# A change to a kernel

A Trainium2 kernel in raw Bass for eight cores. Each change is traced through the code before it is run; then its result is given, and at the end why.

## The inputs

From the reference program:

~~~python
D_MODEL = 1024
BATCH = 8
SEQ = 4096
DEPTH = 4
CHUNK = 64
MEM_TOKENS = 256
N_EVEN = (DEPTH + 1) // 2
N_ODD = DEPTH // 2
HGRN_HEADS = 4
HGRN_DK = 128
HGRN_DV = 128
HGRN_KEY = HGRN_HEADS * HGRN_DK
HGRN_VAL = HGRN_HEADS * HGRN_DV
SSD_HEADS = 8
SSD_HEADDIM = 64
SSD_DINNER = SSD_HEADS * SSD_HEADDIM
SSD_GROUPS = 2
SSD_STATE = 128
SSD_CONV = 4
SSD_CONV_CH = SSD_DINNER + 2 * SSD_GROUPS * SSD_STATE
AB_SPLIT_SIZES = (HGRN_KEY, HGRN_KEY, HGRN_VAL, HGRN_VAL, SSD_DINNER, SSD_CONV_CH, SSD_HEADS)
AB_IN = sum(AB_SPLIT_SIZES)
AB_OUT = HGRN_VAL + SSD_DINNER
CONF_KERNEL = 31
XATTN_HEADS = 4
XATTN_HD = D_MODEL // XATTN_HEADS
D_FF = 4 * D_MODEL
EPS = 1e-6
kernel_name = "hybrid_hgrn2_ssd_conformer_trunk"
def setup_inputs(seed: int = 0) -> dict:
    key = jax.random.key(seed)
    ks = iter(jax.random.split(key, 64))
    f32 = jnp.float32
    def nrm(shape, scale):
        return jax.random.normal(next(ks), shape, f32) * scale
    def gain(shape):
        return 1.0 + 0.02 * jax.random.normal(next(ks), shape, f32)
    D = D_MODEL
    dt0 = jnp.exp(jax.random.uniform(next(ks), (N_EVEN, SSD_HEADS), f32) * (jnp.log(0.1) - jnp.log(0.001)) + jnp.log(0.001))
    return {
        "x": nrm((BATCH, SEQ, D), 1.0),
        "mem": nrm((BATCH, MEM_TOKENS, D), 1.0),
        "mem_norm_w": gain((D,)),
        "norm_mix_w": gain((DEPTH, D)),
        "ab_w_in": nrm((N_EVEN, D, AB_IN), D ** -0.5),
        "hgrn_lb_logits": nrm((N_EVEN, HGRN_KEY), 0.5),
        "hgrn_out_norm_w": gain((N_EVEN, HGRN_VAL)),
        "ssd_conv_w": nrm((N_EVEN, SSD_CONV, SSD_CONV_CH), SSD_CONV ** -0.5),
        "ssd_conv_b": nrm((N_EVEN, SSD_CONV_CH), 0.02),
        "ssd_dt_bias": dt0 + jnp.log(-jnp.expm1(-dt0)),
        "ssd_a_log": jnp.log(jax.random.uniform(next(ks), (N_EVEN, SSD_HEADS), f32, 1.0, 16.0)),
        "ssd_d": gain((N_EVEN, SSD_HEADS)),
        "ssd_norm_w": gain((N_EVEN, SSD_DINNER)),
        "ab_w_out": nrm((N_EVEN, AB_OUT, D), AB_OUT ** -0.5),
        "cv_w_pw1": nrm((N_ODD, D, 2 * D), D ** -0.5),
        "cv_b_pw1": nrm((N_ODD, 2 * D), 0.02),
        "cv_w_dw": nrm((N_ODD, CONF_KERNEL, D), CONF_KERNEL ** -0.5),
        "cv_b_dw": nrm((N_ODD, D), 0.02),
        "cv_ln_w": gain((N_ODD, D)),
        "cv_ln_b": nrm((N_ODD, D), 0.02),
        "cv_w_pw2": nrm((N_ODD, D, D), D ** -0.5),
        "cv_b_pw2": nrm((N_ODD, D), 0.02),
        "norm_xattn_w": gain((DEPTH, D)),
        "xattn_wq": nrm((DEPTH, D, D), D ** -0.5),
        "xattn_wk": nrm((DEPTH, D, D), D ** -0.5),
        "xattn_wv": nrm((DEPTH, D, D), D ** -0.5),
        "xattn_wo": nrm((DEPTH, D, D), D ** -0.5),
        "norm_mlp_w": gain((DEPTH, D)),
        "mlp_w1": nrm((DEPTH, D, D_FF), D ** -0.5),
        "mlp_w2": nrm((DEPTH, D_FF, D), D_FF ** -0.5),
        "final_norm_w": gain((D,)),
    }
~~~

## The kernel

This version passes the check below. Parts that the changes do not touch are left out, as marked.

~~~python
import numpy as np
import concourse.bass as bass
import concourse.mybir as mybir
from concourse.bass_utils import run_bass_kernel_spmd
F32 = mybir.dt.float32
BF16 = mybir.dt.bfloat16
ALU = mybir.AluOpType
AF = mybir.ActivationFunctionType
ENGS = ("pe", "act", "dve", "pool", "sp")
D = 1024
T = 4096
TB = 512
NST = T // TB
KC = 8
MEM = 256
DFF = 4096
EPS = 1e-6
AB_IN = 3592
NTA, NTC, NQT, NRW, NYD, NSET, NSZ = 2, 1, 1, 2, 2, 2, 1
NXB, NVT, NPT, NMB = 1, 1, 1, 1
NBIAS, NAC = 100.0, 1
CBIAS = 0.0
VRK = "y"
RESERVE = 3
PRIO, PSC = 0, 29
UH = 30
UW = UH + T
RW = TB + 28
class Op:
    __slots__ = ("eng", "idx", "fn", "deps", "dma_waits", "signal", "val", "dma_sem")
    def __init__(self, eng, idx, fn):
        self.eng = eng
        self.idx = idx
        self.fn = fn
        self.deps = {}
        self.dma_waits = {}
        self.signal = False
        self.val = 0
        self.dma_sem = None
class VBank:
    def __init__(self, prog, key, kind):
        self.prog, self.key, self.kind = prog, key, kind
        self.phys = None
        prog.vbs[key] = self
    @property
    def ap(self):
        return self.prog.banks[0 if self.phys is None else self.phys]
    def __getitem__(self, i):
        return self.ap[i]
    def rearrange(self, *a, **k):
        return self.ap.rearrange(*a, **k)
class Prog:
# ... lines 53 to 83 left out
    def _bufname(k):
        return k[0] if isinstance(k, tuple) else k
    def _record(self, op, tok, reads, writes, after=()):
# ... lines 87 to 89 left out
        def add(t):
            if t is None:
                return
            if t[0] == "c":
# ... lines 94 to 157 left out
    DEF_W = {"pe": 256, "act": 384, "dve": 384, "pool": 512, "sp": 0}
    def op(self, eng, fn, reads=(), writes=(), w=None):
        writes = list(writes) + [k for k in reads if k in self.vbs and k not in writes]
        self.pending.append(("c", eng, None, fn, tuple(reads), tuple(writes), w, False, self._after(writes), self.bias))
        if self.read_hook is not None:
            self.read_hook(reads)
    def dma(self, eng, semname, fn, reads=(), writes=(), w=None, is_out=False, n=1):
        self.pending.append(("d", eng, (semname, n), fn, tuple(reads), tuple(writes), w, is_out, self._after(writes), self.bias))
    def vbank(self, kind):
        self.nvb += 1
        return VBank(self, ("vb", self.nvb), (self.stage, kind))
    def _after(self, writes):
        out = set()
        for k in writes:
            nm = self._bufname(k)
            if nm in self.olds and k not in self.begun:
                self.begun.add(k)
                out |= self.olds[nm]
        return out
    class _Fake:
        def __init__(self):
            self.call = None
        def __getattr__(self, name):
            def f(*a, **k):
                self.call = (name, a, k)
                return self
            return f
    @staticmethod
    def _fsize(ap):
        n = 1
        for d in ap.shape[1:]:
            n *= d
        return n
    ACT_CLS = None
    def _probe(self, fn):
        fk = Prog._Fake()
        fn(fk)
        return fk.call
    @staticmethod
    def _act_class(call):
        if call[0] != "activation":
            return None
        f = call[2].get("func")
        if f in (AF.Exp, AF.Ln):
            return "E"
        if f in (AF.Silu, AF.Tanh):
            return "U"
        if f == AF.Sigmoid:
            return "S"
        return None
# ... lines 208 to 231 left out
        sb = all(not x.tensor.name.startswith("ps") for x in srcs)
# ... lines 233 to 247 left out
    def _dense(aps):
        return all(x.ap[-1][0] == 1 for x in aps)
# ... lines 250 to 269 left out
    LAT = 0.2
    DMA_FIXED = 1.9
    DMA_RATE = 300e3
# ... lines 273 to 328 left out
        def lat(i):
            return self.DMA_FIXED + durs[i][1] / self.DMA_RATE if recs[i][0] == "d" else durs[i][1]
# ... lines 331 to 361 left out
        def bank_for(i):
            kd = self.vbs[head[i]].kind
            if not bank_free or turn[kd][-1] != i:
                return None
            if held[kd] > 0:
                reserve = sum(1 for x, c in kind_left.items() if x != kd and x[0] <= kd[0] and c > 0 and held[x] == 0)
                if len(bank_free) - min(reserve, RESERVE) < 1:
                    return None
            return min(bank_free, key=lambda x: (bank_free[x], x))
# ... lines 371 to 463 left out
    def _op_now(self, eng, fn, reads=(), writes=(), after=()):
        o = Op(eng, len(self.ops[eng]), fn)
        self.ops[eng].append(o)
        tok = ("c", eng, o.idx)
        self._record(o, tok, reads, writes, after)
        return tok
    def _dma_now(self, eng, semname, fn, reads=(), writes=(), after=()):
        semname, count = semname
        if semname not in self.dma_sems:
            self.dma_sems[semname] = [self.nc.alloc_semaphore("d_" + semname), 0]
# ... lines 474 to 482 left out
    def final_wait(self, eng, toks):
        self.flush()
        o = Op(eng, len(self.ops[eng]), None)
        self.ops[eng].append(o)
        for t in toks:
            if t[0] == "c":
                if o.deps.get(t[1], -1) < t[2]:
                    o.deps[t[1]] = t[2]
                    self.ops[t[1]][t[2]].signal = True
            else:
                if o.dma_waits.get(t[1], 0) < t[2]:
                    o.dma_waits[t[1]] = t[2]
    def emit(self):
        nc = self.nc
        for e in ENGS:
            if self.ops[e]:
                self.esem[e] = nc.alloc_semaphore("e_" + e)
# ... lines 500 to 534 left out
    def __init__(self, nc, P, base, size):
        self.nc, self.P = nc, P
        self.base, self.size = base, size
        self.live = []
        self.freed = []
        self.uid = 0
        self.peak_top = 0
    def alloc(self, name, shape, dtype):
        self.uid += 1
        nm = f"{name}_{self.uid}"
        esz = 4 if dtype == F32 else 2
        n = 1
        for s in shape[1:]:
            n *= s
        nbytes = (n * esz + 63) // 64 * 64
        off = 0
        for _, lo, ln in sorted(self.live, key=lambda x: x[1]):
            if lo - off >= nbytes:
                break
            off = max(off, lo + ln)
        assert off + nbytes <= self.size, f"SBUF arena overflow: {name} {off + nbytes} {self.size}"
        h = self.nc.alloc_sbuf_tensor_at(nm, list(shape), dtype, offset=self.base + off)
        olds = {x for x, lo, ln in self.freed if lo < off + nbytes and off < lo + ln}
        if olds:
            self.P.olds[nm] = olds
        self.live.append((nm, off, nbytes))
        self.peak_top = max(self.peak_top, sum(x[2] for x in self.live))
        return nm, h.ap()
    def mark(self):
        return [x[0] for x in self.live]
    def free(self, names):
        names = set(names)
        self.freed += [x for x in self.live if x[0] in names]
        self.live = [x for x in self.live if x[0] not in names]
    def release(self, mark, keep=()):
        keep = set(mark) | set(keep)
        self.free([x[0] for x in self.live if x[0] not in keep])
def _cols(v):
    v = np.asarray(v, np.float32)
    return np.ascontiguousarray(v.reshape(-1, 128).T)
def _rep(v):
    v = np.asarray(v, np.float32).reshape(1, -1)
    return np.ascontiguousarray(np.repeat(v, 128, axis=0))
# ... lines 578 to 582 left out
    def add(name, arr):
        off[name] = (cur[0], arr.shape[1])
        cols.append(arr)
        cur[0] += arr.shape[1]
# ... lines 587 to 615 left out
    return np.ascontiguousarray(np.concatenate(cols, axis=1)), off
def struct_consts():
    p = np.arange(128)[:, None]
    j = np.arange(128)[None, :]
    ident = (p == j).astype(np.float32)
    tri = (p <= j).astype(np.float32)
    scanmask = np.ones((128, 512), np.float32)
    scanmask[:, ::64] = 0.0
    ones = np.ones((128, 128), np.float32)
    id32 = (p % 32 == np.arange(32)[None, :]).astype(np.float32)
    pmask = ((p <= j) & (p // 64 == j // 64)).astype(np.float32)
    arr = np.concatenate([ident, tri, scanmask, ones, id32, pmask], axis=1)
    off = {"ident": (0, 128), "tri": (128, 128), "scanmask": (256, 512), "ones": (768, 128), "id32": (896, 32), "pmask": (928, 128)}
    return np.ascontiguousarray(arr), off
WEIGHT_NAMES = ["ab_w_in", "ab_w_out", "cv_w_pw1", "cv_w_pw2", "xattn_wq", "xattn_wk", "xattn_wv",
                "xattn_wo", "mlp_w1", "mlp_w2"]
WEIGHT_SHAPES = {"ab_w_in": [2, 1024, 3592], "ab_w_out": [2, 1024, 1024], "cv_w_pw1": [2, 1024, 2048],
# ... lines 633 to 635 left out
class Builder:
    def __init__(self, nc, coff, soff, ncc, nsc):
        self.nc = nc
        self.P = Prog(nc)
        P = self.P
        self.coff, self.soff = coff, soff
        self.xT = nc.dram_tensor("xT", [D, T], F32, kind="ExternalInput").ap()
        self.memT = nc.dram_tensor("memT", [D, MEM], F32, kind="ExternalInput").ap()
        self.cst_d = nc.dram_tensor("consts", [128, ncc], F32, kind="ExternalInput").ap()
        self.sct_d = nc.dram_tensor("sconsts", [128, nsc], F32, kind="ExternalInput").ap()
        self.W = {n: nc.dram_tensor(n, WEIGHT_SHAPES[n], F32, kind="ExternalInput").ap() for n in WEIGHT_NAMES}
        self.yT = nc.dram_tensor("yT", [D, T], F32, kind="ExternalOutput").ap()
        self.ud = nc.dram_tensor("uconv", [D, UW], BF16, kind="Internal").ap()
        self.scr = [nc.dram_tensor(f"scr{i}", [D, T], F32, kind="Internal").ap() for i in range(2)]
        total = nc.sbuf_bytes_remaining
        nsm = coff["_nsmall"][0]
        self.cst = nc.alloc_sbuf_tensor("cst", [128, nsm], F32).ap()
        self.sct = nc.alloc_sbuf_tensor("sct", [128, nsc], F32).ap()
        self.ones_bf = nc.alloc_sbuf_tensor("ones_bf", [128, 128], BF16).ap()
        self.ident_bf = nc.alloc_sbuf_tensor("ident_bf", [128, 128], BF16).ap()
        self.dv = nc.alloc_sbuf_tensor("derived", [128, 64], F32).ap()
        probe = nc.alloc_sbuf_tensor("arena_probe", [128, 16], F32)
        self.arena_base = nc.lookup_mloc(probe).addr + 64
        self.A = Arena(nc, P, self.arena_base, nc.SBUF_PARTITION_SIZE_BYTES - self.arena_base)
        self.banks = [nc.alloc_psum_tensor(f"ps{i}", [128, 512], F32).ap() for i in range(8)]
        P.banks = self.banks
# ... lines 662 to 666 left out
        P.read_hook = self._on_reads
# ... lines 668 to 671 left out
        P.op("dve", lambda e: e.tensor_copy(out=self.ident_bf, in_=self.S("ident")), reads=["sct"], writes=["ident_bf"])
    def C(self, name, lo=0, n=None):
        o, w = self.coff[name]
        if n is None:
            n = w - lo
        return self.cst[:, o + lo:o + lo + n]
    def S(self, name):
        o, w = self.soff[name]
        return self.sct[:, o:o + w]
    def bank(self):
        i = self.bank_i
        self.bank_i = (i + 1) % 5
        return ("ps", i), self.banks[i]
    def _on_reads(self, reads):
        for k in reads:
            if k in self.busy:
                self.busy[k] -= 1
                if self.busy[k] <= 0:
                    del self.busy[k]
    def gbank(self, n_reads=1):
        for d in range(8):
            i = (self.g_i + d) % 8
            if ("ps", i) not in self.busy:
                self.g_i = (i + 1) % 8
                self.busy[("ps", i)] = n_reads
                return ("ps", i), self.banks[i]
        raise RuntimeError("no free PSUM bank")
    def load_w(self, name, wd, kchunks, ncols, colblk=512, c0=0, defer=False):
        nm, w = self.A.alloc(name, [128, kchunks, ncols], BF16)
        src = wd.rearrange("(k p) n -> p k n", p=128)
        nblk = (ncols + colblk - 1) // colblk
        nk = (kchunks + 7) // 8
        def keys(col_lo, col_hi, k=None):
            bl = range(col_lo // colblk, (col_hi - 1) // colblk + 1)
            if k is None:
                return [(nm, b, kk) for b in bl for kk in range(nk)]
            return [(nm, b, k // 8) for b in bl]
        def issue():
            self._issue_w(nm, w, src, kchunks, ncols, colblk, c0, nblk)
        if defer:
            return w, keys, issue
        issue()
        return w, keys
    def _issue_w(self, nm, w, src, kchunks, ncols, colblk, c0, nblk):
        for b in range(nblk):
            lo = b * colblk
            hi = min(ncols, lo + colblk)
            kstep = max(1, min(kchunks, 8))
            for k0 in range(0, kchunks, kstep):
                self.wsem = (self.wsem + 1) % 8
                self.P.dma("pool", f"w{self.wsem}",
                           lambda e, lo=lo, hi=hi, k0=k0, kstep=kstep: e.dma_start(
                               out=w[:, k0:k0 + kstep, lo:hi], in_=src[:, k0:k0 + kstep, c0 + lo:c0 + hi]),
                           writes=[(nm, b, k0 // kstep)])
    def rms_rstd(self, x, xkey, n, sq, sqn, rstd, rstdn, ncols=TB, bankfn=None):
        P = self.P
        kb, ps = bankfn(1)
        P.bias = NBIAS
        for c in range(n):
            j = c % 2
            P.op("act", lambda e, c=c, j=j: e.activation(out=sq[:, j, 0:ncols], in_=x[:, c, 0:ncols], func=AF.Square),
                 reads=[xkey(c) if callable(xkey) else xkey], writes=[(sqn, j)])
            P.op("pe", lambda e, c=c, j=j: e.matmul(ps[:, 0:ncols], self.ones_bf, sq[:, j, 0:ncols], start=(c == 0), stop=(c == n - 1)),
                 reads=[(sqn, j), "ones_bf"], writes=[kb])
        P.op("act", lambda e: e.activation(out=rstd[:, 0:ncols], in_=ps[:, 0:ncols], func=AF.Ln, scale=1.0 / (n * 128), bias=EPS),
             reads=[kb], writes=[rstdn])
        P.op("act", lambda e: e.activation(out=rstd[:, 0:ncols], in_=rstd[:, 0:ncols], func=AF.Exp, scale=-0.5),
             reads=[rstdn], writes=[rstdn])
        P.bias = 0.0
    def make_h(self, x, xkey, gain, rstd, rstdn, hT, hTn, ncols=TB):
        self.P.bias = NBIAS
        for c in range(KC):
            self.P.op("dve", lambda e, c=c: e.scalar_tensor_tensor(
                out=hT[:, c, 0:ncols], in0=x[:, c, 0:ncols], scalar=gain[:, c:c + 1], in1=rstd[:, 0:ncols],
                op0=ALU.mult, op1=ALU.mult), reads=[xkey, rstdn, "cst"], writes=[(hTn, c)])
        self.P.bias = 0.0
    def proj(self, ps, kb, w, wkeys, col, hT, hTn, ncols=TB, m=128):
        for k in range(KC):
            self.P.op("pe", lambda e, k=k: e.matmul(ps[0:m, 0:ncols], w[:, k, col:col + m], hT[:, k, 0:ncols],
                                                     start=(k == 0), stop=(k == KC - 1)),
                      reads=wkeys(col, col + m) + [(hTn, k)], writes=[kb])
    def vproj(self, kind, w, wkeys, col, hT, hTn, ncols=TB):
        vb = self.P.vbank(kind)
        self.P.op("pe", lambda e: [e.matmul(vb[:, 0:ncols], w(k, col), hT[:, k, 0:ncols], start=(k == 0), stop=(k == KC - 1))
                                   for k in range(KC)],
                  reads=wkeys(col, col + 128) + [(hTn, k) for k in range(KC)], writes=[vb.key], w=8 * ncols)
        return vb
    def xstore(self, st, c, buf, bufname, sem):
        d = self.dst[c * 128:(c + 1) * 128, st * TB:(st + 1) * TB]
        self.P.dma("sp", sem, lambda e: e.dma_start(out=d, in_=buf), reads=[bufname], writes=[("dr", self.dst_id, st, c)],
                   is_out=(self.dst_id == "y"))
    def begin_stage(self, src, src_id, dst, dst_id):
        self.src, self.src_id, self.dst, self.dst_id = src, src_id, dst, dst_id
        self.mark = self.A.mark()
        self.P.stage += 1
    def end_stage(self):
        self.A.release(self.mark)
    def xload_keys(self, st):
        return [("dr", self.src_id, st, c) for c in range(KC)]
    def stage_mlp(self, l, src, src_id, dst, dst_id, fin=None):
        P, A = self.P, self.A
# ... lines 773 to 778 left out
        xn, xin = A.alloc("xin", [128, KC, TB], F32)
        sqn, sq = A.alloc("sq", [128, 2, TB], BF16)
        rn, rstd = A.alloc("rstd", [128, TB], F32)
        hn, hT = A.alloc("hT", [128, KC, TB], BF16)
        tn, tmp = A.alloc("tmp", [128, 2, TB], BF16)
        w2, k2 = self.load_w("w2", self.W["mlp_w2"][l], 32, D, colblk=1024)
        hidn, hid = A.alloc("hid", [128, 32, TB], BF16)
        xrn, xr = A.alloc("xr", [128, 2, TB], F32)
        if fin is not None:
            fsn, fsq = A.alloc("fsq", [128, 2, TB], BF16)
            frn, frstd = A.alloc("frstd", [128, TB], F32)
            fgain = self.C("g_fin")
        gain = self.C(f"g_mlp{l}")
        srcv = src.rearrange("(c p) t -> p c t", p=128)
        xri = 0
        def ld(st):
            P.dma("sp", "xin0", lambda e, st=st: e.dma_start(out=xin, in_=srcv[:, :, st * TB:(st + 1) * TB]),
                  reads=self.xload_keys(st), writes=[xn])
        ld(0)
        for st in range(NST):
            vr = P.vbank("r")
            self.rms_rstd(xin, xn, KC, sq, sqn, rstd, rn, bankfn=lambda n: (vr.key, vr))
            self.make_h(xin, xn, gain, rstd, rn, hT, hn)
            if st + 1 < NST:
                ld(st + 1)
            for f in range(32):
                ps = self.vproj("h", lambda k, c: w1[:, c // 512, k, c % 512:c % 512 + 128], lambda lo, hi: [(w1n, lo // 512)], f * 128, hT, hn)
                j = f % 2
                P.op("act", lambda e, ps=ps, j=j: e.activation(out=tmp[:, j, :], in_=ps[:, :], func=AF.Relu),
                     reads=[ps.key], writes=[(tn, j)])
                P.op("dve", lambda e, f=f, j=j: e.tensor_tensor(out=hid[:, f, :], in0=tmp[:, j, :], in1=tmp[:, j, :], op=ALU.mult),
                     reads=[(tn, j)], writes=[(hidn, f)])
            if fin is not None:
                vf = P.vbank("f")
            for o in range(KC):
                ps = P.vbank("o")
                for f0 in range(0, 32, 8):
                    P.op("pe", lambda e, f0=f0, o=o, ps=ps: [e.matmul(ps[:, :], w2[:, f, o * 128:(o + 1) * 128], hid[:, f, :],
# ... lines 817 to 820 left out
                P.dma("sp", f"xrl{j}", lambda e, st=st, o=o, j=j: e.dma_start(
                    out=xr[:, j, :], in_=src[o * 128:(o + 1) * 128, st * TB:(st + 1) * TB]),
                    reads=[("dr", src_id, st, o)], writes=[(xrn, j)])
                P.op("dve", lambda e, ps=ps, j=j: e.tensor_tensor(out=xr[:, j, :], in0=ps[:, :], in1=xr[:, j, :], op=ALU.add),
                     reads=[ps.key, (xrn, j)], writes=[(xrn, j)])
                self.xstore(st, o, xr[:, j, :], (xrn, j), f"xrs{j}")
                if fin is not None:
                    P.op("act", lambda e, j=j, o=o: e.activation(out=fsq[:, o % 2, :], in_=xr[:, j, :], func=AF.Square),
                         reads=[(xrn, j)], writes=[(fsn, o % 2)])
                    P.op("pe", lambda e, o=o, vf=vf: e.matmul(vf[:, :], self.ones_bf, fsq[:, o % 2, :], start=(o == 0), stop=(o == KC - 1)),
                         reads=[(fsn, o % 2), "ones_bf"], writes=[vf.key])
            if fin is not None:
                P.op("act", lambda e, vf=vf: e.activation(out=frstd, in_=vf[:, :], func=AF.Ln, scale=1.0 / D, bias=EPS),
                     reads=[vf.key], writes=[frn])
                P.op("act", lambda e: e.activation(out=frstd, in_=frstd, func=AF.Exp, scale=-0.5), reads=[frn], writes=[frn])
                for o in range(KC):
                    j = xri % 2
                    xri += 1
                    P.dma("sp", f"xrl{j}", lambda e, st=st, o=o, j=j: e.dma_start(
                        out=xr[:, j, :], in_=dst[o * 128:(o + 1) * 128, st * TB:(st + 1) * TB]),
                        reads=[("dr", dst_id, st, o)], writes=[(xrn, j)])
                    P.op("dve", lambda e, o=o, j=j: e.scalar_tensor_tensor(
                        out=xr[:, j, :], in0=xr[:, j, :], scalar=fgain[:, o:o + 1], in1=frstd, op0=ALU.mult, op1=ALU.mult),
                        reads=[(xrn, j), frn, "cst"], writes=[(xrn, j)])
                    P.dma("sp", f"xrs{j}", lambda e, st=st, o=o, j=j: e.dma_start(
                        out=fin[o * 128:(o + 1) * 128, st * TB:(st + 1) * TB], in_=xr[:, j, :]),
                        reads=[(xrn, j)], writes=[("dr", "y", st, o)], is_out=True)
        self.end_stage()
    def stage_xattn(self, l, src, src_id, dst, dst_id):
        P, A = self.P, self.A
        self.begin_stage(src, src_id, dst, dst_id)
        wq, kq = self.load_w("wq", self.W["xattn_wq"][l], 8, D)
        wk, kk = self.load_w("wk", self.W["xattn_wk"][l], 8, D)
        wv, kv = self.load_w("wv", self.W["xattn_wv"][l], 8, D)
        mn_, mem = A.alloc("mem", [128, KC, MEM], F32)
        mnn, mnT = A.alloc("mnT", [128, KC, MEM], BF16)
        sqn, sq = A.alloc("sq", [128, 2, TB], BF16)
        rn, rstd = A.alloc("rstd", [128, TB], F32)
        xin2 = [A.alloc(f"xin{i}", [128, KC, TB], F32) for i in range(1)]
        sqn_, sq_ = A.alloc("sqx", [128, 2, TB], BF16)
        rn_, rstd_ = A.alloc("rstdx", [128, TB], F32)
        hn, hT = A.alloc("hT", [128, KC, TB], BF16)
        wo, ko = self.load_w("wo", self.W["xattn_wo"][l], 8, D)
        xin2.append(A.alloc("xin1", [128, KC, TB], F32))
        ktn, KT = A.alloc("KT", [128, KC, MEM], BF16)
        vn, V = A.alloc("V", [128, 2, D], BF16)
        qT2 = [A.alloc(f"qT{i}", [128, KC, TB], BF16) for i in range(2)]
        en, E = A.alloc("E", [128, 4, 2, TB], BF16)
        rdn, rden4 = A.alloc("rden", [128, 4, TB], F32)
        on, oT = A.alloc("oT", [128, KC, TB], BF16)
        xrn, xr = A.alloc("xr", [128, 3, TB], F32)
        gain = self.C(f"g_xat{l}")
        srcv = src.rearrange("(c p) t -> p c t", p=128)
        def bk(kind):
            vb = P.vbank(kind)
            return vb.key, vb
        def ld(st):
            b = st % 2
            P.dma("sp", f"xin{b}", lambda e: e.dma_start(out=xin2[b][1], in_=srcv[:, :, st * TB:(st + 1) * TB]),
                  reads=self.xload_keys(st), writes=[xin2[b][0]])
        def queries(st):
            b = st % 2
            xn, xb = xin2[b]
            qn, qT = qT2[b]
            self.rms_rstd(xb, xn, KC, sq_, sqn_, rstd_, rn_, bankfn=lambda n: bk("r"))
            self.make_h(xb, xn, gain, rstd_, rn_, hT, hn)
            for n in range(KC):
                ps = self.vproj("p", lambda k, c: wq[:, k, c:c + 128], kq, n * 128, hT, hn)
                kb = ps.key
                P.op("act", lambda e, n=n, ps=ps, qT=qT: e.activation(out=qT[:, n, :], in_=ps[:, :], func=AF.Copy, scale=1.0 / 16.0),
                     reads=[kb], writes=[(qn, n)])
        def keys_values():
            for n in range(KC):
                ps = self.vproj("s", lambda k, c: wk[:, k, c:c + 128], kk, n * 128, mnT, mnn, ncols=MEM)
                kb = ps.key
                P.op("act", lambda e, n=n, ps=ps: e.activation(out=KT[:, n, :], in_=ps[:, 0:MEM], func=AF.Copy),
                     reads=[kb], writes=[(ktn, n)])
            for nb in range(2):
                for mt in range(2):
                    kb, ps = bk("v")
                    P.op("pe", lambda e, mt=mt, nb=nb, ps=ps: [e.matmul(
                        ps[:, :], mnT[:, k, mt * 128:(mt + 1) * 128], wv[:, k, nb * 512:(nb + 1) * 512],
                        start=(k == 0), stop=(k == KC - 1)) for k in range(KC)],
                        reads=kv(nb * 512, (nb + 1) * 512) + [(mnn, k) for k in range(KC)], writes=[kb], w=8 * 512)
                    P.op("act", lambda e, mt=mt, nb=nb, ps=ps: e.activation(out=V[:, mt, nb * 512:(nb + 1) * 512], in_=ps[:, :], func=AF.Copy),
                         reads=[kb], writes=[(vn, mt, nb)])
        P.dma("sp", "memx", lambda e: e.dma_start(out=mem, in_=self.memT.rearrange("(c p) t -> p c t", p=128)), writes=[mn_])
        ld(0)
        self.rms_rstd(mem, mn_, KC, sq, sqn, rstd, rn, ncols=MEM, bankfn=lambda n: bk("o"))
        self.make_h(mem, mn_, self.C("g_mem"), rstd, rn, mnT, mnn, ncols=MEM)
        queries(0)
        keys_values()
        xri = 0
        for st in range(NST):
            b = st % 2
            if st + 1 < NST:
                ld(st + 1)
            xn, xb = xin2[b]
            qn, qT = qT2[b]
            if st > 0:
                queries(st)
            for hd in range(4):
                eb = hd
                rden = rden4[:, hd]
                for mt in range(2):
                    kb, ps = bk("s")
                    for dc in range(2):
                        c = 2 * hd + dc
                        P.op("pe", lambda e, c=c, mt=mt, dc=dc, ps=ps, qT=qT: e.matmul(
                            ps[:, :], KT[:, c, mt * 128:(mt + 1) * 128], qT[:, c, :], start=(dc == 0), stop=(dc == 1)),
                            reads=[(ktn, c), (qn, c)], writes=[kb])
                    P.op("act", lambda e, eb=eb, mt=mt, ps=ps: e.activation(out=E[:, eb, mt, :], in_=ps[:, :], func=AF.Exp),
                         reads=[kb], writes=[(en, eb, mt)])
                kb, ps = bk("v")
                for mt in range(2):
                    P.op("pe", lambda e, eb=eb, mt=mt, ps=ps: e.matmul(ps[:, :], self.ones_bf, E[:, eb, mt, :], start=(mt == 0), stop=(mt == 1)),
                         reads=[(en, eb, mt), "ones_bf"], writes=[kb])
                P.op("act", lambda e, ps=ps, rden=rden: e.activation(out=rden, in_=ps[:, :], func=AF.Ln), reads=[kb], writes=[(rdn, hd)])
                P.op("act", lambda e, rden=rden: e.activation(out=rden, in_=rden, func=AF.Exp, scale=-1.0), reads=[(rdn, hd)], writes=[(rdn, hd)])
                for dc in range(2):
                    c = 2 * hd + dc
                    kb, ps = bk("v")
                    for mt in range(2):
                        P.op("pe", lambda e, c=c, mt=mt, eb=eb, ps=ps: e.matmul(
                            ps[:, :], V[:, mt, c * 128:(c + 1) * 128], E[:, eb, mt, :], start=(mt == 0), stop=(mt == 1)),
                            reads=[(vn, mt, c // 4), (en, eb, mt)], writes=[kb])
                    P.op("dve", lambda e, c=c, ps=ps, rden=rden: e.tensor_tensor(out=oT[:, c, :], in0=ps[:, :], in1=rden, op=ALU.mult),
                         reads=[kb, (rdn, hd)], writes=[(on, c)])
            for o in range(KC):
                ps = self.vproj("o", lambda k, c: wo[:, k, c:c + 128], ko, o * 128, oT, on)
                kb = ps.key
                j = xri % 3
                xri += 1
                P.op("dve", lambda e, ps=ps, j=j, o=o, xb=xb: e.tensor_tensor(out=xr[:, j, :], in0=ps[:, :], in1=xb[:, o, :], op=ALU.add),
                     reads=[kb, xn], writes=[(xrn, j)])
                self.xstore(st, o, xr[:, j, :], (xrn, j), f"xrs{j}")
        self.end_stage()
    def stage_conf(self, l, src, src_id, dst, dst_id):
        P, A = self.P, self.A
        o_ = l // 2
        self.begin_stage(src, src_id, dst, dst_id)
        w1, k1 = self.load_w("pw1", self.W["cv_w_pw1"][o_], 8, 2 * D)
        w2, k2 = self.load_w("pw2", self.W["cv_w_pw2"][o_], 8, D)
        xin3 = [A.alloc("xin0", [128, KC, TB], F32)]
        sqxn, sqx = A.alloc("sqx", [128, 2, TB], BF16)
        rn, rstd = A.alloc("rstd", [128, TB], F32)
        hn, hT = A.alloc("hT", [128, KC, TB], BF16)
        wdn, wdw = A.alloc("wdw", [128, KC * 32], F32)
        o_wdw = self.coff[f"wdw{o_}"][0]
# ... lines 970 to 976 left out
        zn, zpad = A.alloc("zpad", [128, KC, 32], BF16)
        sqn, sq = A.alloc("sq", [128, 2, TB], BF16)
        NU = 4
        un, ub = A.alloc("ubuf", [128, NU, TB], BF16)
        NR = 3
        Rn, R = A.alloc("taprows", [128, NR, 4, RW], BF16)
        sgn, sg = A.alloc("sig", [128, 2, TB], BF16)
        xin3 += [A.alloc(f"xin{i}", [128, KC, TB], F32) for i in (1, 2)]
        vb2 = [A.alloc(f"vbuf{i}", [128, KC, TB], F32) for i in range(2)]
        vsn, vs = A.alloc("vsum", [128, TB], F32)
        mnn, mean = A.alloc("mean", [128, TB], F32)
        r2n, rs2 = A.alloc("rs2", [128, TB], F32)
        sTn, sT = A.alloc("sT", [128, KC, TB], BF16)
        xrn, xr = A.alloc("xr", [128, 2, TB], F32)
        gain = self.C(f"g_mix{l}")
        bpw1 = self.C(f"bpw1{o_}")
        bdw = self.C(f"bdw{o_}")
# ... lines 994 to 1003 left out
        def ld(st):
            b = st % 3
            P.dma("sp", f"xin{b}", lambda e: e.dma_start(out=xin3[b][1], in_=srcv[:, :, st * TB:(st + 1) * TB]),
                  reads=self.xload_keys(st), writes=[xin3[b][0]])
        def tap_rows(c, st):
            r0 = c * 128
            t0 = st * TB
            out = []
            for s in range(4):
                n = RW - s // 3
                out.append((s, n, self.ud[r0:r0 + 128, t0 + s:t0 + s + n].rearrange("(g p) t -> p g t", p=32)))
            return out
        def bk(kind):
            vb = P.vbank(kind)
            return vb.key, vb
        ld(0)
        ld(1)
        gi = 0
        for st in range(NST):
            b = st % 3
            if st + 2 < NST:
                ld(st + 2)
            xn, xb = xin3[b]
            vbn, vb = vb2[st % 2]
            self.rms_rstd(xb, xn, KC, sqx, sqxn, rstd, rn, bankfn=lambda n: bk("r"))
# ... lines 1029 to 1088 left out
    def stage_mixer(self, l, src, src_id, dst, dst_id):
        P, A = self.P, self.A
        e_ = l // 2
        HB = TB // 2
        NP_ = TB // 128
        NC_ = TB // 64
# ... lines 1095 to 1103 left out
        gout()
        def win(k, lo, hi):
            for a, b, w_, _, _ in parts:
                if a <= lo and hi <= b:
                    return w_[:, k, lo - a:hi - a]
        def kin(lo, hi):
            for a, b, _, k_, _ in parts:
                if a <= lo and hi <= b:
                    return k_(lo - a, hi - a)
        gain = self.C(f"g_mix{l}")
# ... lines 1114 to 1142 left out
        xn, xin = A.alloc("xin", [128, KC, HB], F32)
        rn, rstd = A.alloc("rstd", [128, HB], F32)
        sqn, sq = A.alloc("sq", [128, 2, TB], BF16)
# ... lines 1146 to 1157 left out
        xrn, xr = A.alloc("xr", [128, 2, TB], F32)
        vtok2 = [A.alloc(f"vtok{i}", [128, NP_, 512], BF16) for i in range(NVT)]
        TSA = [[A.alloc(f"a{i}s{s_}", [128, TB], F32) for i in range(3)] for s_ in range(NTA)]
        TSC = [[A.alloc(f"c{i}s{s_}", [128, TB], F32) for i in range(2)] for s_ in range(NTC)]
        qt2 = [A.alloc(f"qt{i}", [128, 4, TB], BF16) for i in range(NQT)]
        ktn, kt = A.alloc("kt", [128, 2, TB], BF16)
# ... lines 1164 to 1193 left out
        def ring(name, n):
            i = cnt.get(name, 0)
            cnt[name] = i + 1
            return i % n
        def proj(col, hT, hn, kind, w=win, kw=kin):
            return self.vproj(kind, lambda k, c: w(k, c, c + 128), kw, col, hT, hn)
        def norm_in(st):
# ... lines 1201 to 1214 left out
        def hgrn_values(st):
            hn, hT = hT2[st % 2]
            vtn, vtok = vtok2[st % NVT]
            for p in range(NP_):
                vb = P.vbank("p")
                P.op("pe", lambda e, p=p, vb=vb: [e.matmul(vb[:, :], hT[:, k, p * 128:(p + 1) * 128], win(k, 1024, 1536),
                                                           start=(k == 0), stop=(k == KC - 1)) for k in range(KC)],
                     reads=kin(1024, 1536) + [(hn, k) for k in range(KC)], writes=[vb.key], w=8 * 512)
                P.op("act", lambda e, p=p, vb=vb: e.activation(out=vtok[:, p, :], in_=vb[:, :], func=AF.Copy), reads=[vb.key], writes=[(vtn, p)])
# ... lines 1224 to 1336 left out
        def ssd_dt(st):
            hn, hT = hT2[st % 2]
            D_ = dts[:, st % 2]
# ... lines 1340 to 1363 left out
        def ssd_chunk(st, q):
# ... lines 1365 to 1367 left out
            S_ = sets[gq % NSET]
# ... lines 1369 to 1375 left out
            D_ = dts[:, st % 2]
# ... lines 1377 to 1458 left out
        def project_out(st):
            for o in range(KC):
                vb = proj(o * 128, yT, yn_, "g", lambda k, lo, hi: wout[:, k, lo:hi], kout)
                j = ring("xr", 2)
                P.dma("sp", f"xrl{j}", lambda e, o=o, j=j: e.dma_start(
                    out=xr[:, j, :], in_=src[o * 128:(o + 1) * 128, st * TB:(st + 1) * TB]), reads=[("dr", src_id, st, o)], writes=[(xrn, j)])
                P.op("dve", lambda e, vb=vb, j=j: e.tensor_tensor(out=xr[:, j, :], in0=vb[:, :], in1=xr[:, j, :], op=ALU.add),
                     reads=[vb.key, (xrn, j)], writes=[(xrn, j)])
                self.xstore(st, o, xr[:, j, :], (xrn, j), f"xrs{j}")
        norm_in(0)
        for st in range(NST):
# ... lines 1470 to 1485 left out
            for q in range(NP_):
                ssd_chunk(st, q)
                P.bias = CBIAS
                hgrn_C(st, q)
                P.bias = 0.0
            project_out(st)
        self.end_stage()
def kind_is_final(stg):
    return stg[0] == "final"
def build_program(stages, ncc, nsc, coff, soff):
    nc = bass.Bass("TRN2", target_bir_lowering=False)
    B = Builder(nc, coff, soff, ncc, nsc)
    bufs = {"x": B.xT, "y": B.yT, "s0": B.scr[0], "s1": B.scr[1]}
    cur = "x"
    nxt = 0
    for i, stg in enumerate(stages):
        if kind_is_final(stg):
            continue
        fused = i + 1 < len(stages) and kind_is_final(stages[i + 1])
        last = (i == len(stages) - 1)
        dst = "y" if last else f"s{nxt}"
        if not last:
            nxt = 1 - nxt
        kind = stg[0]
        if kind == "mlp":
            B.stage_mlp(stg[1], bufs[cur], cur, bufs[dst], dst, fin=B.yT if fused else None)
        elif kind == "xattn":
            B.stage_xattn(stg[1], bufs[cur], cur, bufs[dst], dst)
        elif kind == "conf":
            B.stage_conf(stg[1], bufs[cur], cur, bufs[dst], dst)
        elif kind == "mixer":
            B.stage_mixer(stg[1], bufs[cur], cur, bufs[dst], dst)
        cur = dst
    B.P.flush()
    B.P.final_wait("sp", B.P.out_tokens)
    B.P.emit()
    return nc, B
FULL_STAGES = []
for _l in range(4):
    FULL_STAGES.append(("mixer", _l) if _l % 2 == 0 else ("conf", _l))
    FULL_STAGES.append(("xattn", _l))
    FULL_STAGES.append(("mlp", _l))
FULL_STAGES.append(("final",))
def run(inputs, stages=None):
    stages = FULL_STAGES if stages is None else stages
    x = np.asarray(inputs["x"], np.float32)
    mem = np.asarray(inputs["mem"], np.float32)
    consts, coff = pack_consts(inputs)
    sconsts, soff = struct_consts()
    nc, B = build_program(stages, consts.shape[1], sconsts.shape[1], coff, soff)
    wts = {n: np.ascontiguousarray(np.asarray(inputs[n], np.float32)) for n in WEIGHT_NAMES}
    in_maps = []
    for b in range(8):
        m = {"xT": np.ascontiguousarray(x[b].T), "memT": np.ascontiguousarray(mem[b].T),
             "consts": consts, "sconsts": sconsts}
        m.update(wts)
        in_maps.append(m)
    res = run_bass_kernel_spmd(nc, in_maps, core_ids=list(range(8)))
    out = np.stack([np.ascontiguousarray(r["yT"].T) for r in res.results], axis=0)
    return out.astype(np.float32)
def kernel(**inputs):
    return run(inputs)
~~~

## The check

Each version is built for the chip and then run in the instruction-level simulator with its race detector on. The run must end, and the outputs must be finite and agree with the reference within bounds. A version can fail by a data race, a semaphore race, a deadlock, NaN or inf, wrong values, a read of memory that it has not written, or a refusal by the build. The simulator fills memory that was never written with NaN and refuses most reads of bytes that still belong to an earlier tile.

## Change 1, to the kernel above

~~~diff
--- before.py
+++ after.py
@@ -19,10 +19,10 @@
 NTA, NTC, NQT, NRW, NYD, NSET, NSZ = 2, 1, 1, 2, 2, 2, 1
 NXB, NVT, NPT, NMB = 1, 1, 1, 1
 NBIAS, NAC = 100.0, 1
-CBIAS = 0.0
+CBIAS = 100.0
 VRK = "y"
 RESERVE = 3
-PRIO, PSC = 0, 29
+PRIO, PSC = 60, 29
 UH = 30
 UW = UH + T
 RW = TB + 28
@@ -849,28 +849,36 @@
     def stage_xattn(self, l, src, src_id, dst, dst_id):
         P, A = self.P, self.A
         self.begin_stage(src, src_id, dst, dst_id)
-        wq, kq = self.load_w("wq", self.W["xattn_wq"][l], 8, D)
         wk, kk = self.load_w("wk", self.W["xattn_wk"][l], 8, D)
-        wv, kv = self.load_w("wv", self.W["xattn_wv"][l], 8, D)
+        wqT, kq = self.load_w("wqT", self.W["xattn_wq"][l], 8, D)
         mn_, mem = A.alloc("mem", [128, KC, MEM], F32)
         mnn, mnT = A.alloc("mnT", [128, KC, MEM], BF16)
         sqn, sq = A.alloc("sq", [128, 2, TB], BF16)
         rn, rstd = A.alloc("rstd", [128, TB], F32)
-        xin2 = [A.alloc(f"xin{i}", [128, KC, TB], F32) for i in range(1)]
+        wv, kv = self.load_w("wv", self.W["xattn_wv"][l], 8, D)
+        wo, ko = self.load_w("wo", self.W["xattn_wo"][l], 8, D)
+        xin2 = [A.alloc("xin0", [128, KC, TB], F32)]
         sqn_, sq_ = A.alloc("sqx", [128, 2, TB], BF16)
         rn_, rstd_ = A.alloc("rstdx", [128, TB], F32)
         hn, hT = A.alloc("hT", [128, KC, TB], BF16)
-        wo, ko = self.load_w("wo", self.W["xattn_wo"][l], 8, D)
+        ktn, KT = A.alloc("KT", [128, KC, MEM], BF16)
+        vtn, VT = A.alloc("VT", [128, KC, MEM], BF16)
+        an, QK = A.alloc("QK", [128, KC, D], BF16)
+        vwn, VW = A.alloc("VW", [128, KC, D], BF16)
         xin2.append(A.alloc("xin1", [128, KC, TB], F32))
-        ktn, KT = A.alloc("KT", [128, KC, MEM], BF16)
-        vn, V = A.alloc("V", [128, 2, D], BF16)
-        qT2 = [A.alloc(f"qT{i}", [128, KC, TB], BF16) for i in range(2)]
         en, E = A.alloc("E", [128, 4, 2, TB], BF16)
-        rdn, rden4 = A.alloc("rden", [128, 4, TB], F32)
-        on, oT = A.alloc("oT", [128, KC, TB], BF16)
+        pn_, Pm = A.alloc("Pm", [128, 4, 2, TB], BF16)
+        rdn, rden2 = A.alloc("rden", [128, 2, TB], F32)
         xrn, xr = A.alloc("xr", [128, 3, TB], F32)
         gain = self.C(f"g_xat{l}")
         srcv = src.rearrange("(c p) t -> p c t", p=128)
+        evn = [0]
+        def evict(out, vb, n, key, scale=1.0):
+            evn[0] += 1
+            if evn[0] % 2:
+                P.op("act", lambda e: e.activation(out=out, in_=vb[:, 0:n], func=AF.Copy), reads=[vb.key], writes=[key])
+            else:
+                P.op("dve", lambda e: e.tensor_copy(out=out, in_=vb[:, 0:n]), reads=[vb.key], writes=[key])
         def bk(kind):
             vb = P.vbank(kind)
             return vb.key, vb
@@ -878,81 +886,63 @@
             b = st % 2
             P.dma("sp", f"xin{b}", lambda e: e.dma_start(out=xin2[b][1], in_=srcv[:, :, st * TB:(st + 1) * TB]),
                   reads=self.xload_keys(st), writes=[xin2[b][0]])
-        def queries(st):
-            b = st % 2
-            xn, xb = xin2[b]
-            qn, qT = qT2[b]
-            self.rms_rstd(xb, xn, KC, sq_, sqn_, rstd_, rn_, bankfn=lambda n: bk("r"))
-            self.make_h(xb, xn, gain, rstd_, rn_, hT, hn)
-            for n in range(KC):
-                ps = self.vproj("p", lambda k, c: wq[:, k, c:c + 128], kq, n * 128, hT, hn)
-                kb = ps.key
-                P.op("act", lambda e, n=n, ps=ps, qT=qT: e.activation(out=qT[:, n, :], in_=ps[:, :], func=AF.Copy, scale=1.0 / 16.0),
-                     reads=[kb], writes=[(qn, n)])
-        def keys_values():
-            for n in range(KC):
-                ps = self.vproj("s", lambda k, c: wk[:, k, c:c + 128], kk, n * 128, mnT, mnn, ncols=MEM)
-                kb = ps.key
-                P.op("act", lambda e, n=n, ps=ps: e.activation(out=KT[:, n, :], in_=ps[:, 0:MEM], func=AF.Copy),
-                     reads=[kb], writes=[(ktn, n)])
-            for nb in range(2):
-                for mt in range(2):
-                    kb, ps = bk("v")
-                    P.op("pe", lambda e, mt=mt, nb=nb, ps=ps: [e.matmul(
-                        ps[:, :], mnT[:, k, mt * 128:(mt + 1) * 128], wv[:, k, nb * 512:(nb + 1) * 512],
-                        start=(k == 0), stop=(k == KC - 1)) for k in range(KC)],
-                        reads=kv(nb * 512, (nb + 1) * 512) + [(mnn, k) for k in range(KC)], writes=[kb], w=8 * 512)
-                    P.op("act", lambda e, mt=mt, nb=nb, ps=ps: e.activation(out=V[:, mt, nb * 512:(nb + 1) * 512], in_=ps[:, :], func=AF.Copy),
-                         reads=[kb], writes=[(vn, mt, nb)])
         P.dma("sp", "memx", lambda e: e.dma_start(out=mem, in_=self.memT.rearrange("(c p) t -> p c t", p=128)), writes=[mn_])
         ld(0)
-        self.rms_rstd(mem, mn_, KC, sq, sqn, rstd, rn, ncols=MEM, bankfn=lambda n: bk("o"))
+        self.rms_rstd(mem, mn_, KC, sq, sqn, rstd, rn, ncols=MEM, bankfn=lambda n: bk("s"))
         self.make_h(mem, mn_, self.C("g_mem"), rstd, rn, mnT, mnn, ncols=MEM)
-        queries(0)
-        keys_values()
+        for w, kw, T_, tn in ((wk, kk, KT, ktn), (wv, kv, VT, vtn)):
+            for n in range(KC):
+                vb = self.vproj("s", lambda k, c: w[:, k, c:c + 128], kw, n * 128, mnT, mnn, ncols=MEM)
+                evict(T_[:, n, :], vb, MEM, (tn, n))
+            if w is wk:
+                for k in range(KC):
+                    for hp in range(2):
+                        vb = P.vbank("s")
+                        P.op("pe", lambda e, k=k, hp=hp, vb=vb: [
+                            e.matmul(vb[:, i * MEM:(i + 1) * MEM], wqT[:, 4 * hp + 2 * i + j, k * 128:(k + 1) * 128], KT[:, 4 * hp + 2 * i + j, :],
+                                     start=(j == 0), stop=(j == 1)) for i in range(2) for j in range(2)],
+                            reads=kq(k * 128, (k + 1) * 128) + [(ktn, 4 * hp + j) for j in range(4)], writes=[vb.key], w=4 * MEM)
+                        evict(QK[:, k, hp * 512:(hp + 1) * 512], vb, 512, (an, k, hp))
+        for c in range(KC):
+            h, mt = c // 2, c % 2
+            for nb in range(2):
+                vb = P.vbank("s")
+                P.op("pe", lambda e, h=h, mt=mt, nb=nb, vb=vb: [
+                    e.matmul(vb[:, :], VT[:, 2 * h + j, mt * 128:(mt + 1) * 128], wo[:, 2 * h + j, nb * 512:(nb + 1) * 512],
+                             start=(j == 0), stop=(j == 1)) for j in range(2)],
+                    reads=ko(nb * 512, (nb + 1) * 512) + [(vtn, 2 * h), (vtn, 2 * h + 1)], writes=[vb.key], w=2 * 512)
+                evict(VW[:, c, nb * 512:(nb + 1) * 512], vb, 512, (vwn, c, nb))
         xri = 0
         for st in range(NST):
             b = st % 2
             if st + 1 < NST:
                 ld(st + 1)
             xn, xb = xin2[b]
-            qn, qT = qT2[b]
-            if st > 0:
-                queries(st)
+            self.rms_rstd(xb, xn, KC, sq_, sqn_, rstd_, rn_, bankfn=lambda n: bk("r"))
+            self.make_h(xb, xn, gain, rstd_, rn_, hT, hn)
             for hd in range(4):
-                eb = hd
-                rden = rden4[:, hd]
+                rden = rden2[:, hd % 2]
+                rk = (rdn, hd % 2)
                 for mt in range(2):
-                    kb, ps = bk("s")
-                    for dc in range(2):
-                        c = 2 * hd + dc
-                        P.op("pe", lambda e, c=c, mt=mt, dc=dc, ps=ps, qT=qT: e.matmul(
-                            ps[:, :], KT[:, c, mt * 128:(mt + 1) * 128], qT[:, c, :], start=(dc == 0), stop=(dc == 1)),
-                            reads=[(ktn, c), (qn, c)], writes=[kb])
-                    P.op("act", lambda e, eb=eb, mt=mt, ps=ps: e.activation(out=E[:, eb, mt, :], in_=ps[:, :], func=AF.Exp),
-                         reads=[kb], writes=[(en, eb, mt)])
-                kb, ps = bk("v")
+                    vb = self.vproj("p", lambda k, c: QK[:, k, c:c + 128], lambda lo, hi: [(an, k, lo // 512) for k in range(KC)],
+                                    hd * 256 + mt * 128, hT, hn)
+                    P.op("act", lambda e, hd=hd, mt=mt, vb=vb: e.activation(out=E[:, hd, mt, :], in_=vb[:, :], func=AF.Exp, scale=1.0 / 16.0),
+                         reads=[vb.key], writes=[(en, hd, mt)])
+                vb = P.vbank("v")
+                P.op("pe", lambda e, hd=hd, vb=vb: [e.matmul(vb[:, :], self.ones_bf, E[:, hd, mt, :], start=(mt == 0), stop=(mt == 1)) for mt in range(2)],
+                     reads=[(en, hd, 0), (en, hd, 1), "ones_bf"], writes=[vb.key], w=2 * TB)
+                P.op("act", lambda e, vb=vb, rden=rden: e.activation(out=rden, in_=vb[:, :], func=AF.Ln), reads=[vb.key], writes=[rk])
+                P.op("act", lambda e, rden=rden: e.activation(out=rden, in_=rden, func=AF.Exp, scale=-1.0), reads=[rk], writes=[rk])
                 for mt in range(2):
-                    P.op("pe", lambda e, eb=eb, mt=mt, ps=ps: e.matmul(ps[:, :], self.ones_bf, E[:, eb, mt, :], start=(mt == 0), stop=(mt == 1)),
-                         reads=[(en, eb, mt), "ones_bf"], writes=[kb])
-                P.op("act", lambda e, ps=ps, rden=rden: e.activation(out=rden, in_=ps[:, :], func=AF.Ln), reads=[kb], writes=[(rdn, hd)])
-                P.op("act", lambda e, rden=rden: e.activation(out=rden, in_=rden, func=AF.Exp, scale=-1.0), reads=[(rdn, hd)], writes=[(rdn, hd)])
-                for dc in range(2):
-                    c = 2 * hd + dc
-                    kb, ps = bk("v")
-                    for mt in range(2):
-                        P.op("pe", lambda e, c=c, mt=mt, eb=eb, ps=ps: e.matmul(
-                            ps[:, :], V[:, mt, c * 128:(c + 1) * 128], E[:, eb, mt, :], start=(mt == 0), stop=(mt == 1)),
-                            reads=[(vn, mt, c // 4), (en, eb, mt)], writes=[kb])
-                    P.op("dve", lambda e, c=c, ps=ps, rden=rden: e.tensor_tensor(out=oT[:, c, :], in0=ps[:, :], in1=rden, op=ALU.mult),
-                         reads=[kb, (rdn, hd)], writes=[(on, c)])
+                    P.op("dve", lambda e, hd=hd, mt=mt, rden=rden: e.tensor_tensor(out=Pm[:, hd, mt, :], in0=E[:, hd, mt, :], in1=rden, op=ALU.mult),
+                         reads=[(en, hd, mt), rk], writes=[(pn_, 2 * hd + mt)])
+            Pv = Pm.rearrange("p h m t -> p (h m) t")
             for o in range(KC):
-                ps = self.vproj("o", lambda k, c: wo[:, k, c:c + 128], ko, o * 128, oT, on)
-                kb = ps.key
+                vb = self.vproj("o", lambda k, c: VW[:, k, c:c + 128], lambda lo, hi: [(vwn, k, lo // 512) for k in range(KC)], o * 128, Pv, pn_)
                 j = xri % 3
                 xri += 1
-                P.op("dve", lambda e, ps=ps, j=j, o=o, xb=xb: e.tensor_tensor(out=xr[:, j, :], in0=ps[:, :], in1=xb[:, o, :], op=ALU.add),
-                     reads=[kb, xn], writes=[(xrn, j)])
+                P.op("dve", lambda e, vb=vb, j=j, o=o, xb=xb: e.tensor_tensor(out=xr[:, j, :], in0=vb[:, :], in1=xb[:, o, :], op=ALU.add),
+                     reads=[vb.key, xn], writes=[(xrn, j)])
                 self.xstore(st, o, xr[:, j, :], (xrn, j), f"xrs{j}")
         self.end_stage()
     def stage_conf(self, l, src, src_id, dst, dst_id):
@@ -1526,6 +1516,9 @@
     FULL_STAGES.append(("xattn", _l))
     FULL_STAGES.append(("mlp", _l))
 FULL_STAGES.append(("final",))
+def extra_inputs(inputs):
+    wq = np.asarray(inputs["xattn_wq"], np.float32)
+    return {"xattn_wq": np.ascontiguousarray(wq.transpose(0, 2, 1))}
 def run(inputs, stages=None):
     stages = FULL_STAGES if stages is None else stages
     x = np.asarray(inputs["x"], np.float32)
@@ -1534,6 +1527,7 @@
     sconsts, soff = struct_consts()
     nc, B = build_program(stages, consts.shape[1], sconsts.shape[1], coff, soff)
     wts = {n: np.ascontiguousarray(np.asarray(inputs[n], np.float32)) for n in WEIGHT_NAMES}
+    wts.update(extra_inputs(inputs))
     in_maps = []
     for b in range(8):
         m = {"xT": np.ascontiguousarray(x[b].T), "memT": np.ascontiguousarray(mem[b].T),
~~~

### Trace

1. The hunks in order.
 - `CBIAS = 100.0` and `PRIO, PSC = 60, 29`: scheduling numbers only. `CBIAS` is set around `hgrn_C`; no buffer is touched.
 - `stage_xattn` allocations: `wq` becomes `wqT`; `wv` and `wo` move; `VT`, `QK`, `VW`, `Pm` are new; `V`, `qT2`, `oT` go; `rden` shrinks to two slots. A helper `evict` alternates ACT and DVE.
 - The setup: `queries` and `keys_values` go. A loop over `(wk, kk, KT, ktn), (wv, kv, VT, vtn)` projects memory, with QK built inside it and VW after it. All these banks are kind `"s"`.
 - The step loop: scores from `QK` and `hT`, softmax into `Pm`, output from `VW` and `Pm`.
 - `extra_inputs` transposes `xattn_wq` on the host, and `run` applies it.

2. Does space hold? Per partition, eight buffers of 16384 bytes (wk, wqT, wv, wo, xin0, QK, VW, xin1) make 131072. mem, hT, E and Pm add 32768. mnT, KT, VT and rden add 16384. sq, rstd, sqx and rstdx add 8192, and xr adds 6144. The total is 194560. In the passing final MLP stage the printed allocations plus `w1` (32 x 128 columns by 8 chunks in BF16, by its indexing `w1[:, c // 512, k, ...]`) come to 202752. The arena therefore holds 194560.

3. Is the algebra of QK right? The host transposes wq, so row `k*128+p` of the loaded tile is a query channel d and a column is a model channel D. For `k=0, hp=0`, `wqT[:, 0..3, 0:128]` times `KT[:, 0..3, :]` gives [D, m]: chunks 0 and 1 fill columns 0:256 (head 0), chunks 2 and 3 fill 256:512 (head 1). At `k=7, hp=1` the chunks are 4 to 7, heads 2 and 3, stored at 512:1024. The score reads column `hd*256 + mt*128`, which agrees.

4. Do two accumulation groups in one bank damage each other? The list runs i=0 with j=0,1, then i=1 with j=0,1. The second start comes after the first group has ended. The Trainium skill's PSUM page states that the first-matmul flag clears bits over the bank and leaves the data. The first half survives.

5. VW: chunk c=2h+mt uses `VT[:, 2h+j, mt*128:...]` against rows `2h+j` of `wo`, giving [m, D]. `Pv` merges (h m) in the same order, and `Pm` is written under `(pn_, 2 * hd + mt)`, which `vproj` reads as `(hTn, k)`. For c=0, 3 and 7 the pairs are (0,0), (1,1) and (3,1). The names match.

6. Which weight does each memory projection actually read? The new call is
 `vb = self.vproj("s", lambda k, c: w[:, k, c:c + 128], kw, n * 128, mnT, mnn, ncols=MEM)`
 inside `for w, kw, T_, tn in (...)`. The inner lambda takes `k` and `c` as arguments, but `w` is the loop variable of `stage_xattn` and is not bound as a default.
 `vproj` wraps it: `P.op("pe", lambda e: [e.matmul(vb[:, 0:ncols], w(k, col), ...)])`. `P.op` does `self.pending.append(("c", eng, None, fn, ...))`; it does not call `fn`. The build flushes at `B.P.flush()` after all stages, and neither `begin_stage`, `vbank` nor `op` flushes in its printed lines. When `fn` runs, the loop has ended.

7. By hand: first trip, w=wk, n=0..7 appends eight ops whose lambdas share one cell for `w`. Second trip, w=wv, n=0..7 appends eight more. Nothing in `stage_xattn` assigns `w` afterwards, so the cell holds `wv`. All sixteen ops, when called, use `wv[:, k, c:c+128]`. `col`, `ncols` and `hT` are parameters of `vproj` and `vb` is made inside it, so those differ correctly per call. `T_[:, n, :]` is evaluated at the call to `evict`, so the first eight results still go to KT. KT then holds the value projection.

8. What do the K ops wait for? `reads=wkeys(col, col + 128) + ...` is evaluated at once with `kw=kk`. The eight K ops therefore carry dependencies on wk's blocks, `(wk name, 0, 0)` for n=0..3 and `(wk name, 1, 0)` for n=4..7, plus `mnT`. No dependency on wv's blocks is recorded, yet their operand is `wv`.

9. Could something else order wv's load before those matmuls? Each weight has two 512-column blocks, hence two DMAs with `self.wsem = (self.wsem + 1) % 8`. wk takes two semaphores, wqT the next two, wv the next two, wo the last two: eight distinct ones. A wait on wk's semaphores says nothing of wv's. The DMA page of the Trainium skill says that nothing orders DMAs across the engines and that only the completion semaphore does, so wv being issued on the same Pool queue gives no order either.

10. Could PE have passed a wait for wv earlier? The ops with wv keys are the eight V projections, whose banks are also kind `"s"`. `bank_for` returns None where `turn[kd][-1] != i`; taken as order of creation, the V banks follow the K banks. The printed line does not show how `turn` is filled, but K also precedes V in program order, and K's first op needs only wk and `mnT`. The mem norm and `make_h` read `mem`, `sq`, `rstd` and constants, never wv. In the reverse direction, wv's DMA waits for `_after` tokens of earlier tenants of its bytes, not for the K ops, since those are not recorded under wv's name. Neither order exists.

11. Remaining places. `evict` takes `out`, `vb`, `n` and `key` as parameters, so its deferred lambdas bind per call. The QK and VW lambdas bind `k, hp, vb` and `h, mt, nb, vb` as defaults. The lambdas over `QK` and `VW` name tiles that are not rebound. ACT and DVE read PSUM and write SBUF, which is legal. `rden` slot reuse is keyed `(rdn, hd % 2)`.

12. Weighing. Two faults come from one line. K projections read `wv` while its DMA write is ordered by nothing, and KT receives values in place of keys. The unordered access comes first, at the opening matmuls of the first cross-attention stage, and a race detector meets it whether or not the load has landed in time. Wrong values would follow if the run went on; stale bytes of the mixer stage are another face of the same read. `_record` and `flush` are partly unseen, but they cannot add a key that the op does not carry. The forecast is a data race between wv's load and the K projection.

Verdict before the run: it fails with a data race (chance of passing: 3 in 100).

### Result

The version read memory that it had not written, or went out of bounds.

~~~text
RuntimeError: Attempt to read data for sbuf tensor wv_59_101 (id: 70) accessed memory that's potentially conflicting with
  - winc_3_45 (line 556, 
~~~

## Trying a fix

Steps 6 to 9 found it: the rebound `w` makes the K projections read `wv_59_101` (id 70) with no wait for its load, so its bytes still belong to `winc_3_45`, allocated at line 556 in `Arena.alloc`; the message is cut there. `w` must be bound per trip.

~~~diff
--- before.py
+++ after.py
@@ -893,5 +893,5 @@
         for w, kw, T_, tn in ((wk, kk, KT, ktn), (wv, kv, VT, vtn)):
             for n in range(KC):
-                vb = self.vproj("s", lambda k, c: w[:, k, c:c + 128], kw, n * 128, mnT, mnn, ncols=MEM)
+                vb = self.vproj("s", lambda k, c, w=w: w[:, k, c:c + 128], kw, n * 128, mnT, mnn, ncols=MEM)
                 evict(T_[:, n, :], vb, MEM, (tn, n))
             if w is wk:
~~~

The default fixes `wk` for the first eight projections and `wv` for the next eight, matching their `kw` keys; `vproj` passes only `k` and `col`, so the default stands. The other deferred lambdas bind per call or name fixed tiles. Buffers and banks are unchanged. What remains is what the early stop hid: rounding of `QK` and `VW` to BF16, and the order under `PRIO` 60. Neither looks likely to break the check. Chance of passing: 88 in 100.

The patched version passed the check.

The run confirms the cure: each projection now reads the weight whose keys it waits for, and the check passes, though the patched version was not run on a chip. The patch gives up nothing of the change and adds no wait; the printed code shows no other place with this slip. The folded `QK` and `VW` and the new `CBIAS` and `PRIO` passed together, so no hunk is proven alone.

## Why change 1 failed

The rule that decides is that most reads of bytes which still belong to an earlier tile are refused; it comes from the stated check. A closure looks up a loop variable when it is called, while the recorded reads are fixed when the operation is appended. Before the change `keys_values` named `wk` and `wv` in separate lambdas, and neither name was rebound.

A chip would be harmed (not run): by the code every K projection multiplies by `wv`, so KT is wrong whenever the load lands; and the Trainium skill's DMA page gives only the completion semaphore as proof that data has landed, and that wait is missing.

The trace in hindsight. Steps 6 to 10 reached the cause; step 12 ranked its faces wrongly. It said "a race detector meets it whether or not the load has landed in time" and placed stale bytes behind that, as "another face of the same read". They are that, and they are the face that the run reported. The step assumed that the race report comes first, so the verdict named a data race, which is not what the run reported. The stated check also refuses most reads of bytes that still belong to an earlier tile, and the arena gives freed bytes to new tiles, recording their earlier tenants in `self.P.olds[nm] = olds`.

By their keys the K operations need only wk and the memory norm, while wv's load is recorded after wk's and wqT's on Pool and waits for the old tenants through `_after`. A K read before wv's first write was therefore the likely order, and a refused read of memory not yet written the better forecast; the exact timing needs the scheduler.

Step 2's sum, 194560, recounts correctly. Step 9's eight distinct semaphores also recount. Step 12's second fault, values in place of keys in KT, is absent from the patched version through the same `w=w`.

To carry over. When a builder defers operand lambdas, check each captured loop variable against the keys recorded at once; if they name different buffers, the operation records no wait for what it reads, and unless something else orders that read after the load, this is a fault whatever the timing. To tell which failure is reported, ask whether the real operand has had its first write in bytes taken from an earlier tile.
